# A change to a kernel

A Trainium2 kernel in Tile. Each change is traced through the code before it is run; then its result is given, and at the end why.

## The inputs

From the reference program:

~~~python
D_MODEL = 1024
BATCH = 1
SEQ = 1024
DEPTH = 2
CHUNK = 64
N_A_LAYERS = DEPTH // 2
N_B_LAYERS = DEPTH - N_A_LAYERS
GMLP_BLOCK = 128
GMLP_WIDTH = D_MODEL
GMLP_GROUPS = 8
GMLP_GROUP_DIM = GMLP_WIDTH // GMLP_GROUPS
N_HEADS = 16
HEAD_DIM = D_MODEL // N_HEADS
LEFT_CHUNKS = 8
BAND = (LEFT_CHUNKS + 1) * CHUNK
PAD = LEFT_CHUNKS * CHUNK
REL_CLIP = 128
REL_SIZE = 2 * REL_CLIP + 1
D_FF = ((8 * D_MODEL // 3 + 127) // 128) * 128
CONV_WIDTH = 3
EPS = 1e-6
NEG_INF = -1e30
kernel_name = "hybrid_gmlp_chunkattn_yoco_convffn"
_drawn_inputs = setup_inputs
def setup_inputs(seed: int = 0) -> dict:
    key = jax.random.key(seed)
    ks = jax.random.split(key, 20)
    nrm = lambda k, shape, s: jax.random.normal(k, shape, jnp.float32) * s
    gain = lambda k, shape: 1.0 + nrm(k, shape, 0.02)
    HD = N_HEADS * HEAD_DIM
    return {
        "x": nrm(ks[0], (BATCH, SEQ, D_MODEL), 1.0),
        "a_norm_g": gain(ks[1], (N_A_LAYERS, D_MODEL)),
        "a_w_in": nrm(ks[2], (N_A_LAYERS, D_MODEL, 2 * GMLP_WIDTH), D_MODEL ** -0.5),
        "a_v_norm_g": gain(ks[3], (N_A_LAYERS, GMLP_WIDTH)),
        "a_w_s": nrm(ks[4], (N_A_LAYERS, GMLP_GROUPS, GMLP_BLOCK, GMLP_BLOCK), GMLP_BLOCK ** -0.5),
        "a_b_s": 1.0 + nrm(ks[5], (N_A_LAYERS, GMLP_GROUPS, GMLP_BLOCK), 0.01),
        "a_w_out": nrm(ks[6], (N_A_LAYERS, GMLP_WIDTH, D_MODEL), GMLP_WIDTH ** -0.5),
        "kv_norm_g": gain(ks[7], (D_MODEL,)),
        "w_kv": nrm(ks[8], (D_MODEL, 2 * HD), D_MODEL ** -0.5),
        "b_norm_g": gain(ks[9], (N_B_LAYERS, D_MODEL)),
        "b_w_q": nrm(ks[10], (N_B_LAYERS, D_MODEL, HD), D_MODEL ** -0.5),
        "b_rel_bias": nrm(ks[11], (N_B_LAYERS, N_HEADS, REL_SIZE), 0.5),
        "b_w_o": nrm(ks[12], (N_B_LAYERS, HD, D_MODEL), HD ** -0.5),
        "f_norm_g": gain(ks[13], (DEPTH, D_MODEL)),
        "f_w_in": nrm(ks[14], (DEPTH, D_MODEL, 2 * D_FF), D_MODEL ** -0.5),
        "f_conv_w": nrm(ks[15], (DEPTH, CONV_WIDTH, 2 * D_FF), CONV_WIDTH ** -0.5),
        "f_conv_b": nrm(ks[16], (DEPTH, 2 * D_FF), 0.01),
        "f_w_down": nrm(ks[17], (DEPTH, D_FF, D_MODEL), D_FF ** -0.5),
        "final_norm_g": gain(ks[18], (D_MODEL,)),
    }
def setup_inputs(seed=0):
    import zlib
    import numpy as np
    out = dict(_drawn_inputs(seed))
    spreads = {}
    factors = {'a_norm_g': 2.825,
     'a_v_norm_g': 6.2,
     'a_b_s': 8.0,
     'kv_norm_g': 8.0,
     'b_norm_g': 8.0,
     'f_norm_g': 3.267,
     'f_conv_b': 6.822,
     'final_norm_g': 8.412,
     'b_rel_bias': 3.492}
    for name, (base, spread) in spreads.items():
        noise = np.random.default_rng([zlib.crc32(name.encode()), seed]).standard_normal(out[name].shape)
        drawn = base * np.exp(spread * noise) if base else spread * noise
        out[name] = __import__('jax').numpy.asarray(drawn.astype(out[name].dtype))
    for name, factor in factors.items():
        out[name] = (out[name] * factor).astype(out[name].dtype)
    return out
~~~

## The kernel

This version passes the check below. Parts that the changes do not touch are left out, as marked.

~~~python
from contextlib import ExitStack
import numpy as np
import concourse.bass as bass
import concourse.tile as tile
from concourse import mybir
from concourse._compat import with_exitstack
F32 = mybir.dt.float32
F32R = mybir.dt.float32r
AF = mybir.ActivationFunctionType
ALU = mybir.AluOpType
AX = mybir.AxisListType
PSUM = bass.MemoryType.PSUM
DRAM = bass.MemoryType.DRAM
P = 128
# ... lines 15 to 27 stand in the diff
C_CW = 48
C_CB = C_CW + 2 * 3 * 2 * NF
C_B256 = C_CB + 2 * 2 * NF
C_N = C_B256 + NH
def f32(ap):
    return ap.bitcast(F32)
@with_exitstack
def trunk(ctx: ExitStack, tc: tile.TileContext, x, a_win, a_wst, a_bs, a_wout, w_kv, w_q, w_o,
          f_win, f_wdown, bias, cst, consts, fgain, out):
    nc = tc.nc
    V, S, G = nc.vector, nc.scalar, nc.gpsimd
    ctx.enter_context(tc.manual_schedule(engines={mybir.EngineType.PE}))
    clock, pending, inside = [0.0], [], [False]
    def tick(n=H):
        clock[0] += max(n / 2400, 0.107) + 0.0025
        if inside[0]:
            return
        inside[0] = True
        while pending and pending[0][0] <= clock[0]:
            pending.pop(0)[2]()
        inside[0] = False
    def put_off(us, fn):
        pending.append((clock[0] + us, len(pending), fn))
        pending.sort(key=lambda e: e[0])
    def catch_up():
        while pending:
            pending.pop(0)[2]()
# ... lines 55 to 61 stand in the diff
        psum["ctx"] = ExitStack()
        psum["a"] = psum["ctx"].enter_context(tc.tile_pool(name="pj", bufs=bufs, space=PSUM, reuse_waits="tile"))
        psum["s"] = psum["ctx"].enter_context(tc.tile_pool(name="sm", bufs=4, space=PSUM, reuse_waits="tile"))
        psum["n"] = n
    def close_psum():
        psum["ctx"].close()
    def psA(name):
        return psum["a"].tile([P, psum["n"]], F32, tag="pj", name=name)
    def psS(name):
        return psum["s"].tile([P, H], F32, tag="sm", name=name)
# ... lines 72 to 80 left out
    G.memset(mhalf, -0.5)
    def col(c):
        return cc[:, c:c + 1]
    def split(hi, lo, src, eng=V):
        S.copy(hi, src)
        eng.tensor_tensor(lo, src, f32(hi), op=ALU.subtract)
    def mm3(ps, terms):
        n = len(terms)
        for i, (wh, wl, xh, xl) in enumerate(terms):
            nc.tensor.matmul(ps, wh, xh, start=i == 0, stop=False)
            tick(ps.shape[1])
            nc.tensor.matmul(ps, wl, xh, start=False, stop=False)
            tick(ps.shape[1])
# ... lines 94 to 100 stand in the diff
            G.tensor_tensor(raw, raw, cc[:, gain:gain + KD].unsqueeze(2).broadcast_to([P, KD, P]), op=ALU.mult)
        hi = pool.tile([P, KD, P], F32R, tag="whi", name="whi")
        lo = pool.tile([P, KD, P], F32R, tag="wlo", name="wlo")
        split(hi, lo, raw)
        return hi, lo
    def proj(ps, w, xs):
        for _ in products(ps, w, xs, range(KD), KD - 1):
            pass
    def products(ps, w, xs, ks, last):
        wh, wl = w
        n = ps.shape[1]
        for k in ks:
            while xs[k] is None:
                pending.pop(0)[2]()
            nc.tensor.matmul(ps, wh[:, k, :], xs[k][0], start=k == 0, stop=False)
            tick(n)
            yield
            nc.tensor.matmul(ps, wl[:, k, :], xs[k][0], start=False, stop=False)
            tick(n)
            yield
        for k in ks:
            nc.tensor.matmul(ps, wh[:, k, :], xs[k][1], start=False, stop=k == last)
            tick(n)
            yield
    class Halves:
        def __init__(self, tiles):
            self.tiles = [t.rearrange("p (k c) -> p k c", c=P) for t in tiles]
        def __getitem__(self, i):
            return self.tiles[i[1] // 4][i[0], i[1] % 4, i[2]]
    def load_w_y(src):
        raw = wr.tile([P, KD, P], F32, tag="raw", name="raw")
        nc.sync.dma_start(raw, src)
        ys = [new_y() for _ in range(2)]
        for i in range(2):
            split(*ys[i], raw.rearrange("p k c -> p (k c)")[:, halves[i]])
        return tuple(Halves(t) for t in zip(*ys))
    def rstd_of(ms, n, pool):
        v = pool.tile([P, NB], F32, tag="st", name="st")
        r = pool.tile([P, NB], F32, tag="st", name="st")
        V.tensor_scalar(v[:, :n], ms, EPS, None, op0=ALU.add)
        G.tensor_tensor(r[:, :n], v[:, :n], mhalf[:, :n], op=ALU.pow)
        return r
    def spread(r, pool):
        dg = pool.tile([P, 4, P], F32, tag="f", name="dg")
        V.tensor_tensor(dg, ident.unsqueeze(1).broadcast_to([P, 4, P]),
                        r[:, 0:4].unsqueeze(2).broadcast_to([P, 4, P]), op=ALU.mult)
        bc = psS("bc")
# ... lines 148 to 154 stand in the diff
            S.activation(a, h, AF.Square)
        else:
            sq = pool.tile([P, H], F32, tag="f", name="sq")[:, 0:h.shape[1]]
            S.activation(sq, h, AF.Square)
            (V if m % 2 else G).tensor_tensor(a, a, sq, op=ALU.add)
    def rstd_rows(acc, pool, n=4):
        pm = psS("pm")
        for i in range(n):
            for j in range(2):
                nc.tensor.matmul(pm[:, i:i + 1], acc[j][:, i * P:(i + 1) * P], mean1, start=j == 0, stop=j == 1)
        return rstd_of(pm[:, 0:n], n, pool)
    def new_y():
        return yp.tile([P, H], F32R, tag="yh", name="yh"), yp.tile([P, H], F32R, tag="yl", name="yl")
    def norm_tile(h, bc, k, gain, pool):
        y = pool.tile([P, H], F32, tag="f", name="y")
        if gain is None:
            V.tensor_tensor(y, h, bc, op=ALU.mult)
        else:
            V.scalar_tensor_tensor(y, h, col(gain + k), bc, op0=ALU.mult, op1=ALU.mult)
        yh, yl = new_y()
        split(yh, yl, y, V if k % 2 else G)
        return yh, yl
# ... lines 177 to 200 stand in the diff
        wsh = a1.tile([P, KD, P], F32R, name="wsh")
        wsl = a1.tile([P, KD, P], F32R, name="wsl")
        bsb = a1.tile([P, KD, P], F32, name="bsb")
        def load_x(t):
            hs = halves[t]
            st = a2.tile([P, 4], F32, tag="xst", name="xst")
            st2 = a2.tile([P, 4, 2], F32, tag="xst2", name="xst2")
            xs = []
            for i in range(4):
                x2 = []
                for j in range(2):
                    x2.append(a8.tile([P, H], F32, tag="x", name="xt"))
                xs.append(x2)
# ... lines 214 to 221 left out
            def part(k):
                hk = h[k][:, hs]
                yh, yl = ys[t][k] = new_y()
# ... lines 225 to 235 left out
        def first_rstd(r):
            rb = a2.tile([P, H], F32, tag="rb", name="rb")
            S.copy(rb, spread(r, npl))
            return rb
        def gate(ys, rb, w):
# ... lines 241 to 256 left out
            for g in range(KD):
# ... lines 258 to 266 left out
                put_off(2.2, lambda g=g, vT=vT: value(g, vT))
            gs = [None] * KD
            def spatial(g, u):
                vn = npl.tile([P, H], F32, tag="f", name="vn")
                V.tensor_tensor(vn.rearrange("p (n c) -> p n c", c=P), vs[g].rearrange("p (n c) -> p n c", c=P),
                                vr[0][:, 0:4].unsqueeze(2).broadcast_to([P, 4, P]), op=ALU.mult)
                vh = a2.tile([P, H], F32R, tag="vh", name="vh")
                vl = a2.tile([P, H], F32R, tag="vl", name="vl")
                split(vh, vl, vn)
                put_off(1.5 + 1.5 * (g == 0), lambda: mix(g, u, vh, vl))
            def mix(g, u, vh, vl):
                sp = psS("sp")
# ... lines 279 to 285 stand in the diff
                V.tensor_tensor(s, s, u, op=ALU.mult)
                gh = yp.tile([P, H], F32R, tag="yh", name="gh")
                gl = yp.tile([P, H], F32R, tag="yl", name="gl")
                split(gh, gl, s)
                gs[g] = (gh, gl)
            for g in range(KD):
                w = load_w(a_win[g])
                ps = psA("ups")
                proj(ps, w, ys)
                u = a2.tile([P, H], F32, tag="u", name="u")
                V.tensor_tensor(u, ps, rb[0], op=ALU.mult)
                S.activation(u, u, AF.Gelu_apprx_tanh)
                put_off(5.0 if g == 0 else 0, lambda g=g, u=u: spatial(g, u))
# ... lines 299 to 309 stand in the diff
        ys = [[None] * KD, [None] * KD]
        load, transpose, part, stats = load_x(0)
        rb0, rb1 = [], []
        with tc.manual_schedule(engines={mybir.EngineType.Activation, mybir.EngineType.DVE}):
            load(0)
            for k in range(4):
                transpose(k, psA("xT"))
            for k in range(4):
                part(k)
            w = load_w(a_win[KD])
# ... lines 320 to 326 left out
        def load_ws():
            wsf = wr.tile([P, KD, P], F32, tag="raw", name="wsf")
# ... lines 329 to 331 left out
            split(wsh, wsl, wsf)
        put_off(15, load_ws)
        gs = gate(ys[0], rb0, w)
        load, transpose, part, stats = load_x(1)
        load(0)
        load(1)
        catch_up()
        r1 = stats()
        for k in range(KD):
            put_off(2.0 * k, lambda k=k: (transpose(k, psS("xT")), part(k)))
        put_off(16, lambda: rb1.append(first_rstd(r1)))
        acc = out_a(0, gs)
# ... lines 344 to 453 stand in the diff
    h_ctx.close()
    LAST = KD - 1
    os_ = [[None] * KD, [None] * KD]
    rows = [(slice(0, 64), slice(64, P)), (slice(64, P), slice(0, 64))]
    def psO(name):
        return psum["a"].tile([P, H], F32, tag="po", name=name)
    def psP(name):
        return psum["a"].tile([P, H], F32, tag="pr", name=name)
    def load_o(k, t):
# ... lines 463 to 468 stand in the diff
        QE, QS, KM, KS = ([b1.tile([P, T], F32R, name=f"{n}{c}") for c in range(2)] for n in ("qe", "qs", "km", "ks"))
        VH, VL = ([b1.tile([P, NB, P], F32R, name=f"{n}{c}") for c in range(2)] for n in ("vh", "vl"))
        for c in range(2):
            own, oth = rows[c]
            for tl, off, tag in ((QE[c], P, "o"), (KM[c], P + T, "den")):
                for hs in halves:
                    e = b2.tile([P, H], F32, tag=tag, name="e")
                    nc.sync.dma_start(e[oth], consts[oth, off + hs.start:off + hs.stop])
                    S.copy(tl[oth, hs], e[oth])
            G.memset(f32(VH[c][:, :, oth]), 1.0)
            G.memset(f32(VL[c][:, :, oth]), 0.0)
        parts = {}
        def operand(p, what, w, t):
            hs = halves[t]
            if t == 0:
                if what == "v":
                    parts[p, what] = [b1.tile([P, NB, 64], F32R, tag=f"v{n}", name=f"v{n}") for n in ("hi", "lo")]
# ... lines 486 to 495 stand in the diff
            if what == "q":
                S.mul(hi[:, hs], ps, 0.125)
                V.scalar_tensor_tensor(lo[:, hs], ps, 0.125, f32(hi[:, hs]), op0=ALU.mult, op1=ALU.subtract)
            elif what == "k":
                S.copy(hi[:, hs], ps)
                V.tensor_tensor(lo[:, hs], ps, f32(hi[:, hs]), op=ALU.subtract)
            else:
                vT = b2.tile([P, H], F32, tag="vT", name="vT")
                S.copy(vT, ps)
                put_off(1.2, lambda: transpose_v(vT, t, hi, lo))
        def heads():
            order = [(p, what) for p in range(1, KD) for what in ("q", "k", "v")]
            w = weights(*order[0])
            for n, (p, what) in enumerate(order):
                nw = weights(*order[n + 1]) if n + 1 < len(order) else None
# ... lines 511 to 513 left out
        def transpose_v(vT, t, hi, lo):
# ... lines 515 to 519 left out
            for c, vh, vl in ((0, VH[0][:, ns, 0:64], VL[0][:, ns, 0:64]), (1, hi[:, ns, :], lo[:, ns, :])):
                src = ptv[:, :, rows[c][0]]
# ... lines 522 to 534 left out
        class Max:
            def __init__(self, hd):
                self.hd, self.c = hd, hd % 2
                self.bt = b2.tile([P, 512], F32, tag="bias", name="bias")
                nc.sync.dma_start(self.bt, bias[hd])
                self.ma = b2.tile([P, NB], F32, tag="ma", name="ma")
                self.mb = b2.tile([P, NB], F32, tag="mb", name="mb")
            def block(self, b):
                c, bt, ma, mb = self.c, self.bt, self.ma, self.mb
                q = QE[c][:, b * P:(b + 1) * P]
                n2 = 1 if b == 0 else 2
                k0 = max(b - 4, 0)
                ps = psS("mx")[:, 0:n2 * P]
                nc.tensor.matmul(ps, q, KM[c][:, (b + 1 - n2) * P:(b + 1) * P], start=True, stop=True)
                tick(ps.shape[1])
                junk = b1.tile([P, 2 * P], F32, tag="junk", name="junk")
                V.tensor_tensor_reduce(junk[:, :n2 * P], ps, bt[:, 512 - n2 * P:512], 1.0, -3e38, op0=ALU.add, op1=ALU.max,
                                       accum_out=mb[:, b:b + 1])
                if b >= 2:
                    ps = psS("mx")[:, 0:(b - 1 - k0) * P]
                    nc.tensor.matmul(ps, q, KM[c][:, k0 * P:(b - 1) * P], start=True, stop=True)
                    tick(ps.shape[1])
                    V.reduce_max(ma[:, b:b + 1], ps, axis=AX.X)
                if b == NB - 1:
                    V.scalar_tensor_tensor(mb[:, 2:], ma[:, 2:], col(C_B256 + self.hd), mb[:, 2:], op0=ALU.add, op1=ALU.max)
# ... lines 560 to 566 left out
        class Head:
            def __init__(self, hd, bt, done):
                self.hd, self.c, self.bt, self.done = hd, hd % 2, bt, done
                self.po = [None, None]
                self.p = {}
# ... lines 572 to 601 left out
            def value(self, kb):
# ... lines 603 to 605 left out
                for t, (a, b) in enumerate(((q0, min(lo_end, H)), (max(q0, H), lo_end))):
# ... lines 607 to 612 left out
                    last = kb == (NB - 1 if t else 3)
# ... lines 614 to 621 left out
        class Pair:
            def __init__(self, p):
                self.p = p
                self.o, self.den = [None, None], [None, None]
            def done(self, c, t, po):
# ... lines 627 to 635 left out
                V.reciprocal(den, den)
                V.tensor_tensor(o, o, den, op=ALU.mult)
                if p == LAST:
                    oh = yp.tile([P, H], F32R, tag="yh", name="oh")
                    ol = yp.tile([P, H], F32R, tag="yl", name="ol")
                    split(oh, ol, o)
                    os_[t][p] = (oh, ol)
                    return
                oh = b1.tile([P, H], F32R, tag="oh", name="oh")
                ol = b1.tile([P, H], F32R, tag="ol", name="ol")
# ... lines 646 to 661 stand in the diff
            put_off(4.0 + 0.6 * b, lambda b=b: mx.block(b))
        put_off(10.5, mx.row)
        fill = heads()
        while pending:
            next(fill)
        def output(todo):
            for m, w, bank in todo:
                ps = bank("wo")
                yield from products(ps, w, os_[0], range(LAST), None)
                outs.append((m, w, ps))
        outs, head, waiting = [], None, []
        blocks = {2: (0, 1), 3: (2, 3), 4: (4, 5), 5: (6,), 6: (7,)}
        for s in range(NH * NB):
# ... lines 675 to 696 left out
            waiting.append((head, i))
# ... lines 698 to 703 left out
            if hd + 1 < NH:
                if i == 1:
                    mx = Max(hd + 1)
                for b in blocks.get(i, ()):
                    mx.block(b)
            if len(waiting) > LAG:
                h0, b = waiting.pop(0)
                h0.value(b)
            for _ in range(n - n // 2):
                next(fill, None)
            if i == NB - 1 and mx:
                mx.row()
        for h0, b in waiting:
            h0.value(b)
        for _ in fill:
            pass
# ... lines 720 to 752 stand in the diff
        c0, nt = pieces[n].start, (pieces[n].stop - pieces[n].start) // P
        if not fg:
            for j in range(2):
                fg.append(yp.tile([P, H], F32, tag="yl", name="fg"))
                nc.scalar.dma_start(fg[j], fgain[halves[j]].partition_broadcast(P))
        def means():
            r = rstd_rows(acc, npl, nt)
            for i in range(nt):
                for j in range(2):
                    put_off(0.6 * (2 * i + j), lambda i=i, j=j: rows(r, i, j))
        def rows(r, i, j):
            ts = slice(c0 + i * P, c0 + (i + 1) * P)
            ps = psS("fin")
            for k in range(4):
                nc.tensor.transpose(ps[:, k * P:(k + 1) * P], h[j * 4 + k][:, ts], ident)
            o = yp.tile([P, H], F32, tag="yh", name="o")
# ... lines 769 to 775 stand in the diff
    return w.reshape(KD, P, -1, P).transpose(2, 1, 0, 3)
def _cols(v):
    return v.reshape(-1, P).T
def _constants():
    c = np.zeros((P, P + 2 * T), np.float32)
    c[:, :P] = np.eye(P, dtype=np.float32)
# ... lines 782 to 818 left out
def kernel(**inputs):
# ... lines 820 to 823 left out
    for name, a in arrays_of(inputs).items():
        a = np.ascontiguousarray(a)
        arrays[f"in_{name}"] = a
        args.append(nc.dram_tensor(f"in_{name}", a.shape, mybir.dt.from_np(a.dtype), kind="ExternalInput").ap())
    args.append(nc.dram_tensor("out_0", (T, D), F32, kind="ExternalOutput").ap())
# ... lines 829 to 832 left out
~~~

## The check

Each version is built for the chip and then run in the instruction-level simulator with its race detector on. The run must end, and the outputs must be finite and agree with the reference within bounds. A version can fail by a data race, a semaphore race, a deadlock, NaN or inf, wrong values, a read of memory that it has not written, or a refusal by the build. The simulator fills memory that was never written with NaN and refuses most reads of bytes that still belong to an earlier tile. Tile gives a tile its slot at its first write; tiles of one tag take their slots in the order in which the code first writes them, while other ready work may be reordered; a deadlock over slots is found when the kernel is built.

## Change 1, to the kernel above

~~~diff
--- before.py
+++ after.py
@@ -15,13 +15,13 @@
 T = 1024
 D = 1024
 H = 512
+Q = 256
 KD = D // P
 NB = T // P
 FF = 2816
 NF = FF // P
 NH = 16
 LAG = 2
-GROUP = 2
 EPS = 1e-6
 NEG = -1e30
 C_AG, C_VG, C_KVG, C_BG, C_FG = 0, 8, 16, 24, 32
@@ -55,7 +55,6 @@
     cp = ctx.enter_context(tc.tile_pool(name="cp", bufs=1))
     yp = ctx.enter_context(tc.tile_pool(name="yp", bufs=16))
     wr = ctx.enter_context(tc.tile_pool(name="wr", bufs=3))
-    wp = ctx.enter_context(tc.tile_pool(name="wp", bufs=2))
     dp = ctx.enter_context(tc.tile_pool(name="dp", bufs=1, space=DRAM))
     psum = {}
     def open_psum(n, bufs):
@@ -94,7 +93,9 @@
         for i, (wh, wl, xh, xl) in enumerate(terms):
             nc.tensor.matmul(ps, wh, xl, start=False, stop=i == n - 1)
             tick(ps.shape[1])
-    def load_w(src, gain=None, pool=wp):
+    wps = []
+    def load_w(src, gain=None, pool=None):
+        pool = pool or wps[-1]
         raw = wr.tile([P, KD, P], F32, tag="raw", name="raw")
         nc.sync.dma_start(raw, src)
         if gain is not None:
@@ -148,7 +149,7 @@
         nc.tensor.matmul(bc, ones, dg.rearrange("p a b -> p (a b)"), start=True, stop=True)
         return bc
     def new_acc(pool):
-        return [pool.tile([P, H], F32, tag="acc", name="acc", bufs=4) for _ in range(2)]
+        return [pool.tile([P, H], F32, tag="acc", name="acc", bufs=2) for _ in range(2)]
     def square_sum(acc, h, m, pool):
         a = acc[m % 2][:, 0:h.shape[1]]
         if m < 2:
@@ -177,24 +178,105 @@
     def new_h(pool):
         return [pool.tile([P, T], F32, name=f"h{k}") for k in range(KD)]
     halves = [slice(0, H), slice(H, T)]
-    def norm(h, acc, t, gain, ys):
+    def norm(h, r, t, ys):
+        bc = spread(r, npl)
+        def tile_k(k):
+            ys[t][k] = norm_tile(h[k][:, halves[t]], bc, k, None, npl)
+        for k in range(KD):
+            put_off(0.9 * k, lambda k=k: tile_k(k))
+    L, R = slice(0, Q), slice(Q, H)
+    class Right:
+        def __init__(self, h, t, gain, temp):
+            self.h, self.hs, self.gain, self.temp = h, halves[t], gain, temp
+            self.d, self.b, self.t = {}, {}, {}
+        def scale(self, r):
+            self.bc = npl.tile([P, H], F32, tag="bc", name="bc", bufs=1)
+            S.copy(self.bc, spread(r, npl))
+        def put(self, k, src, names, eng):
+            y = new_y()
+            split(*y, src, eng)
+            for n, c in zip(names, (L, R)):
+                self.d[n, k] = tuple(a[:, c] for a in y)
+        def first(self, k):
+            y = [self.temp(i) for i in range(2)]
+            for i in range(2):
+                V.scalar_tensor_tensor(y[i], self.h[k + 4 * i][:, self.hs], col(self.gain + k + 4 * i), self.bc,
+                                       op0=ALU.mult, op1=ALU.mult)
+            tb, t3 = self.temp(2), self.temp(3)
+            V.tensor_tensor(tb[:, L], y[0][:, R], y[0][:, L], op=ALU.subtract)
+            V.tensor_tensor(tb[:, R], y[1][:, R], tb[:, L], op=ALU.subtract)
+            G.tensor_tensor(t3[:, L], y[1][:, R], y[0][:, R], op=ALU.subtract)
+            G.tensor_tensor(t3[:, R], y[1][:, L], tb[:, R], op=ALU.subtract)
+            if k % 2 == 0:
+                self.b[k // 2] = new_y()
+            b = tuple(a[:, R if k % 2 else L] for a in self.b[k // 2])
+            split(*b, y[0][:, L])
+            self.d["B11", k] = b
+            self.put(k, tb, ("T1", "T2"), V)
+            self.t[k] = y[1], t3
+        def second(self, k):
+            y1, t3 = self.t.pop(k)
+            self.put(k, y1, ("B21", "B22"), V)
+            self.put(k, t3, ("T3", "T4"), G if k % 2 else V)
+        def get(self, name, k):
+            while (name, k) not in self.d:
+                pending.pop(0)[2]()
+            return self.d[name, k]
+    def left(src, pool):
+        raw = []
+        for a in src:
+            raw.append(wr.tile([P, KD, P], F32, tag="raw", name="raw"))
+            nc.sync.dma_start(raw[-1], a)
+        (a11, a12), (a21, a22) = ([a.rearrange("p k c -> p (k c)")[:, hs] for hs in halves] for a in raw)
+        d = {}
+        def new(x, y, op):
+            r = pool.tile([P, H], F32, tag="s", name="s", bufs=3)
+            G.tensor_tensor(r, x, y, op=op)
+            return r
+        def put(name, src, eng=V):
+            hi, lo = (pool.tile([P, H], F32R, tag=n, name=n, bufs=8) for n in ("uh", "ul"))
+            split(hi, lo, src, eng)
+            d[name] = tuple(a.rearrange("p (k c) -> p k c", c=P) for a in (hi, lo))
+        s1 = new(a21, a22, ALU.add)
+        put("A11", a11)
+        s2 = new(s1, a11, ALU.subtract)
+        put("S2", s2)
+        put("S1", s1)
+        s3 = new(a11, a21, ALU.subtract)
+        put("A12", a12)
+        s4 = new(a12, s2, ALU.subtract)
+        put("S3", s3)
+        put("A22", a22, G)
+        put("S4", s4, G)
+        return d
+    def block(ps, a, right, name, start=True):
+        wh, wl = a
+        y = [right.get(name, k) for k in range(4)]
+        for k in range(4):
+            nc.tensor.matmul(ps, wh[:, k, :], y[k][0], start=start and k == 0, stop=False, skip_group_check=True)
+            tick(Q)
+            nc.tensor.matmul(ps, wl[:, k, :], y[k][0], start=False, stop=False, skip_group_check=True)
+            tick(Q)
+        for k in range(4):
+            nc.tensor.matmul(ps, wh[:, k, :], y[k][1], start=False, stop=k == 3, skip_group_check=True)
+            tick(Q)
+    def ahead(h, acc, gain, temp):
+        right, rs = Right(h, 0, gain, temp), []
         def means():
-            r = rstd_rows(acc, npl)
-            def scale():
-                bc = spread(r, npl)
-                def tile_k(k):
-                    ys[t][k] = norm_tile(h[k][:, halves[t]], bc, k, gain, npl)
-                for k in range(KD):
-                    put_off(0.9 * k, lambda k=k: tile_k(k))
-            put_off(2.5, scale)
+            rs.append(rstd_rows(acc, npl))
+            put_off(2.5, lambda: right.scale(rs[0]))
+            for k in range(4):
+                put_off(3.5 + 2.5 * k, lambda k=k: right.first(k))
         put_off(3.5, means)
+        return right, rs
     h_ctx = ExitStack()
     hp = h_ctx.enter_context(tc.tile_pool(name="hp", bufs=1, reuse_waits="tile"))
     npool_ctx = ExitStack()
     npl = npool_ctx.enter_context(tc.tile_pool(name="npl", bufs=4, reuse_waits="tile"))
     h = new_h(hp)
     open_psum(H, 4)
-    ysf = [[None] * KD, [None] * KD]
+    wp_ctx = ExitStack()
+    wps.append(wp_ctx.enter_context(tc.tile_pool(name="wp", bufs=2, reuse_waits="tile")))
     with tc.tile_pool(name="a1", bufs=1, reuse_waits="tile") as a1, \
             tc.tile_pool(name="a2", bufs=2, reuse_waits="tile") as a2, \
             tc.tile_pool(name="a8", bufs=8, reuse_waits="tile") as a8:
@@ -279,7 +361,7 @@
                 for i in range(4):
                     c = slice(i * P, (i + 1) * P)
                     mm3(sp[:, c], [(vh[:, c], vl[:, c], wsh[:, g, :], wsl[:, g, :])])
-                s = npl.tile([P, H], F32, tag="s", name="s", bufs=2)
+                s = a2.tile([P, H], F32, tag="s", name="s")
                 V.scalar_tensor_tensor(s.rearrange("p (n c) -> p n c", c=P), sp.rearrange("p (n c) -> p n c", c=P),
                                        col(C_VG + g), bsb[:, g, :].unsqueeze(1).broadcast_to([P, 4, P]),
                                        op0=ALU.mult, op1=ALU.add)
@@ -299,11 +381,12 @@
             return gs
         def out_a(t, gs):
             hs = halves[t]
-            acc = new_acc(npl)
             for m in range(KD):
                 w = load_w(a_wout[m])
                 ps = psA("ops")
                 proj(ps, w, gs)
+                if m == 0:
+                    acc = new_acc(npl)
                 V.tensor_tensor(h[m][:, hs], ps, h[m][:, hs], op=ALU.add)
                 square_sum(acc, h[m][:, hs], m, npl)
             return acc
@@ -344,110 +427,161 @@
         catch_up()
         gs = gate(ys[1], rb1, None)
         catch_up()
-        norm(h, acc, 0, C_FG, ysf)
+        right, rs = ahead(h, acc, C_FG, lambda i: a8.tile([P, H], F32, tag="v", name="t") if i % 2 else
+                          npl.tile([P, H], F32, tag="f", name="t"))
         acc = out_a(1, gs)
-        norm(h, acc, 1, C_FG, ysf)
+        put_off(3.5, lambda: rs.append(rstd_rows(acc, npl)))
+        for k in range(4):
+            right.second(k)
+    wp_ctx.close()
     close_psum()
-    open_psum(T, 2)
-    def ffn(l, h, ys, pieces, after):
-        with tc.tile_pool(name=f"f3_{l}", bufs=3, reuse_waits="tile") as f3:
-            def up(j):
-                cs = [part * NF + j for part in range(2)]
-                ps = [psA("aps") for _ in cs]
-                ws = [load_w(f_win[l, c]) for c in cs]
-                a = [f3.tile([P, T], F32, tag="a", name="a") for part in range(2)]
-                if j < NF - 1:
-                    gh, gl, dh, dl = (f3.tile([P, T], F32R, tag=n, name=n) for n in ("gh", "gl", "dh", "dl"))
-                    g2, d2 = ([(a[:, hs], b[:, hs]) for hs in halves] for a, b in ((gh, gl), (dh, dl)))
+    open_psum(H, 4)
+    def ffn(l, h, right, rs, pieces, after):
+        NP = NF // 2
+        with tc.tile_pool(name=f"f1_{l}", bufs=1, reuse_waits="tile") as f1, \
+                tc.tile_pool(name=f"f2_{l}", bufs=2, reuse_waits="tile") as f2, \
+                tc.tile_pool(name=f"f4_{l}", bufs=4, reuse_waits="tile") as f4:
+            carry = f1.tile([P, 2 * NF, 2], F32, name="carry")
+            G.memset(carry, 0.0)
+            order = [(t, q, part) for t in range(2) for q in range(NP) for part in range(2)]
+            def weights(u):
+                t, q, part = order[u]
+                c = part * NF + 2 * q
+                return left([f_win[l, c], f_win[l, c + 1]], f4)
+            def conv(c, C):
+                a = f4.tile([P, H], F32, tag="a", name="a")
+                cw = C_CW + (l * 3) * 2 * NF + c
+                S.activation(a, C[:, 2:], AF.Identity, bias=col(C_CB + l * 2 * NF + c), scale=col(cw + 2 * 2 * NF))
+                for d in (1, 2):
+                    V.scalar_tensor_tensor(a, C[:, 2 - d:2 - d + H], col(cw + (2 - d) * 2 * NF), a, op0=ALU.mult, op1=ALU.add)
+                return a
+            def new_c(c):
+                C = f2.tile([P, H + 2], F32, tag=f"c{c % 2}", name="c")
+                G.tensor_copy(C[:, 0:2], carry[:, c, :])
+                return C
+            def keep(c, C):
+                G.tensor_copy(carry[:, c, :], C[:, H:])
+            groups = {}
+            def down_w(q, i):
+                raw = wr.tile([P, 2, H], F32, tag="raw", name="draw")
+                nc.sync.dma_start(raw, f_wdown[l, 2 * q * P:(2 * q + 2) * P, halves[i]].rearrange("(j p) c -> p j c", p=P))
+                d = []
+                for j in range(2):
+                    d.append(tuple(f4.tile([P, H], F32R, tag=f"{n}{i}", name=n, bufs=2) for n in ("dh", "dl")))
+                    split(*d[j], raw[:, j, :], G if i else V)
+                return d
+            def down(t, q, m, c0=0, c1=H):
+                gs, ds = groups[t, q]
+                ps = psS("dps")[:, 0:c1 - c0]
+                ms = slice(m % 4 * P, (m % 4 + 1) * P)
+                mm3(ps, [tuple(a[:, ms] for a in ds[m // 4][j]) + tuple(a[:, c0:c1] for a in gs[j]) for j in range(2)])
+                hm = h[m][:, t * H + c0:t * H + c1]
+                V.tensor_tensor(hm, ps, hm, op=ALU.add)
+                return hm
+            late = []
+            def finish():
+                while late:
+                    late.pop(0)()
+            def unit(u, w, right, chunks):
+                t, q, part = order[u]
+                chunks = list(chunks)
+                def chunk():
+                    if chunks:
+                        down(*chunks.pop(0))
+                cs = [part * NF + 2 * q + i for i in range(2)]
+                C = [new_c(c) for c in cs]
+                x, y = psA("x")[:, L], psA("y")[:, L]
+                block(x, w["A11"], right, "B11")
+                p1, u2, u3 = (f1.tile([P, Q], F32, tag=n, name=n) for n in ("p1", "u2", "u3"))
+                S.copy(p1, x)
+                block(y, w["S2"], right, "T2")
+                V.tensor_tensor(u2, y, p1, op=ALU.add)
+                finish()
+                z = psA("z")[:, L]
+                block(z, w["S1"], right, "T1")
+                chunk()
+                block(x, w["A12"], right, "B21", start=False)
+                S.copy(C[0][:, 2:2 + Q], x)
+                block(y, w["S3"], right, "T3", start=False)
+                V.tensor_tensor(u3, y, p1, op=ALU.add)
+                V.tensor_tensor(C[1][:, 2 + Q:], z, u3, op=ALU.add)
+                chunk()
+                chunk()
+                v = psA("v")[:, L]
+                block(v, w["A22"], right, "T4")
+                V.tensor_tensor(C[1][:, 2:2 + Q], v, u3, op=ALU.add)
+                chunk()
+                def last():
+                    block(z, w["S4"], right, "B22", start=False)
+                    V.tensor_tensor(C[0][:, 2 + Q:], z, u2, op=ALU.add)
+                    if t == 0:
+                        for c, a in zip(cs, C):
+                            keep(c, a)
+                    convs[part] = [conv(c, a) for c, a in zip(cs, C)]
+                    if part == 1:
+                        gs = []
+                        for i, (a, b) in enumerate(zip(*convs)):
+                            S.activation(b, b, AF.Silu)
+                            V.tensor_tensor(a, a, b, op=ALU.mult)
+                            g = new_y() if i else tuple(f2.tile([P, H], F32R, tag=n, name=n) for n in ("gh", "gl"))
+                            split(*g, a, G)
+                            gs.append(g)
+                        groups[t, q] = gs, [down_w(q, 0)]
+                late.append(last)
+            convs = [None, None]
+            w = weights(0)
+            for u, (t, q, part) in enumerate(order):
+                if part == 0:
+                    chunks = [(t, q - 2, m) for m in range(4, 8)] if q >= 2 else []
                 else:
-                    g2, d2 = [None] * 2, [None] * 2
-                def conv(part, t0, t1):
-                    cw = C_CW + (l * 3) * 2 * NF + cs[part]
-                    p_, a_ = ps[part], a[part]
-                    S.activation(a_[:, t0:t1], p_[:, t0:t1], AF.Identity, bias=col(C_CB + l * 2 * NF + cs[part]),
-                                 scale=col(cw + 2 * 2 * NF))
-                    for d in (1, 2):
-                        b = max(t0, d)
-                        V.scalar_tensor_tensor(a_[:, b:t1], p_[:, b - d:t1 - d], col(cw + (2 - d) * 2 * NF), a_[:, b:t1],
-                                               op0=ALU.mult, op1=ALU.add)
-                def gated(t0, t1):
-                    hs = slice(t0, t1)
-                    S.activation(a[1][:, hs], a[1][:, hs], AF.Silu)
-                    V.tensor_tensor(a[0][:, hs], a[0][:, hs], a[1][:, hs], op=ALU.mult)
-                    if j == NF - 1:
-                        g2[t0 // H] = new_y()
-                        split(*g2[t0 // H], a[0][:, hs])
-                    else:
-                        split(gh[:, hs], gl[:, hs], a[0][:, hs])
-                def load_d():
-                    raw = wr.tile([P, D], F32, tag="raw", name="draw")
-                    nc.sync.dma_start(raw, f_wdown[l, j * P:(j + 1) * P, :])
-                    if j < NF - 1:
-                        split(dh, dl, raw)
-                    else:
-                        for i in range(2):
-                            d2[i] = new_y()
-                            split(*d2[i], raw[:, halves[i]])
-                if j in (0, NF - 1):
-                    for t in range(2):
-                        if t == 1 and j == NF - 1:
-                            load_d()
-                        for part in range(2):
-                            proj(ps[part][:, halves[t]], ws[part], ys[t])
-                            conv(part, t * H, t * H + H)
-                        gated(t * H, t * H + H)
-                else:
-                    for part in range(2):
-                        for t in range(2):
-                            proj(ps[part][:, halves[t]], ws[part], ys[t])
-                        conv(part, 0, T)
-                    gated(0, T)
-                if j < NF - 1:
-                    load_d()
-                return d2, g2
-            def down(group, m, hs):
-                ps = psS("dps")[:, 0:hs.stop - hs.start]
-                ms = slice(m % 4 * P, (m % 4 + 1) * P)
-                t = hs.start // H
-                ts = slice(hs.start - t * H, hs.stop - t * H)
-                mm3(ps, [tuple(d[:, ms] for d in d2[m // 4]) + tuple(g[:, ts] for g in g2[t]) for d2, g2 in group])
-                V.tensor_tensor(h[m][:, hs], ps, h[m][:, hs], op=ALU.add)
-            group, ready = [], None
-            for j in range(NF):
-                group.append(up(j))
-                if j == NF - 1:
-                    group = ready + group
-                elif ready and j < NF - 2:
+                    chunks = [(t, q - 1, m) for m in range(4)] if 1 <= q < NP - 1 else []
+                nw = weights(u + 1) if u + 1 < len(order) else None
+                unit(u, w, right, chunks)
+                w = nw
+                if part == 0 and q > 0:
+                    groups[t, q - 1][1].append(down_w(q - 1, 1))
+                if (q, part) != (NP - 1, 1):
+                    continue
+                down(t, q - 1, 0)
+                finish()
+                if t == 0:
+                    right = Right(h, 1, C_FG + l * KD, lambda i: f4.tile([P, H], F32, tag="a", name="t") if i % 2 else
+                                  npl.tile([P, H], F32, tag="f", name="t"))
+                    right.scale(rs[1])
+                    for k in range(4):
+                        put_off(3.0 * k, lambda k=k, r=right: (r.first(k), r.second(k)))
+                for m in range(1, KD):
+                    down(t, q - 1, m)
+                groups[t, q][1].append(down_w(q, 1))
+                for n, hs in enumerate(pieces):
+                    if hs.start // H != t:
+                        continue
+                    acc = new_acc(npl)
                     for m in range(KD):
-                        for hs in halves:
-                            down(ready, m, hs)
-                    ready = None
-                if len(group) == GROUP and j < NF - 1:
-                    group, ready = [], group
-            for n, hs in enumerate(pieces):
-                acc = new_acc(npl)
-                for m in range(KD):
-                    down(group, m, hs)
-                    square_sum(acc, h[m][:, hs], m, npl)
-                after(n, acc)
-    ysb = [[None] * KD, [None] * KD]
-    ffn(0, h, ysf, halves, lambda t, acc: norm(h, acc, t, None, ysb))
-    ys = ysb
+                        square_sum(acc, down(t, q, m, hs.start - t * H, hs.stop - t * H), m, npl)
+                    after(n, acc)
+    def weights(p, what, pool=None):
+        return load_w(w_q[p] if what == "q" else w_kv[p + (KD if what == "v" else 0)],
+                      C_BG if what == "q" else C_KVG, pool)
+    rb = []
+    def before_b(n, acc):
+        put_off(3.5, lambda: rb.append(rstd_rows(acc, npl)))
+        if n == 1:
+            catch_up()
+    ffn(0, h, right, rs, halves, before_b)
+    ys = [[None] * KD, [None] * KD]
     hsave = dp.tile([KD, P, T], F32, name="hsave")
     osave = dp.tile([2, KD, P, T], F32, name="osave")
-    def weights(p, what, pool=wp):
-        return load_w(w_q[p] if what == "q" else w_kv[p + (KD if what == "v" else 0)],
-                      C_BG if what == "q" else C_KVG, pool)
-    wv_ctx = ExitStack()
-    w2 = {"q": weights(0, "q"), "k": weights(0, "k"),
-          "v": weights(0, "v", wv_ctx.enter_context(tc.tile_pool(name="wv", bufs=1, reuse_waits="tile")))}
-    ps2, psv = psA("qk"), psA("v")
-    ps2 = {"q": ps2[:, 0:H], "k": ps2[:, H:T], "v": psv[:, 0:H]}
-    for what in "qkv":
-        proj(ps2[what], w2[what], ys[0])
-    proj(psv[:, H:T], w2["v"], ys[1])
-    wv_ctx.close()
-    catch_up()
+    with tc.tile_pool(name="wv", bufs=3, reuse_waits="tile") as wv:
+        ps2 = {}
+        w2 = {what: weights(0, what, wv) for what in "qkv"}
+        for t in range(2):
+            put_off(2.5 * t, lambda t=t: norm(h, rb[t], t, ys))
+        for t in range(2):
+            for what in "qkv":
+                ps2[what, t] = psA(what) if t == 0 or what == "q" else psS(what)
+                proj(ps2[what, t], w2[what], ys[t])
+        catch_up()
     for k in range(KD):
         nc.scalar.dma_start(hsave[k], h[k])
     npool_ctx.close()
@@ -463,6 +597,8 @@
         os_[t][k] = oh, ol = new_y()
         nc.sync.dma_start(f32(oh), osave[0, k, :, halves[t]])
         nc.sync.dma_start(f32(ol), osave[1, k, :, halves[t]])
+    wp_ctx = ExitStack()
+    wps.append(wp_ctx.enter_context(tc.tile_pool(name="wp", bufs=2, reuse_waits="tile")))
     with tc.tile_pool(name="b1", bufs=1, reuse_waits="tile") as b1, \
             tc.tile_pool(name="b2", bufs=2, reuse_waits="tile") as b2, \
             tc.tile_pool(name="b3", bufs=3, reuse_waits="tile") as b3:
@@ -486,10 +622,8 @@
                 else:
                     parts[p, what] = [b2.tile([P, T], F32R, tag=f"t{n}", name=f"t{n}") for n in ("hi", "lo")]
             hi, lo = parts[p, what]
-            if p == t == 0:
-                ps = ps2[what]
-            elif p == 0 and what == "v":
-                ps = psv[:, H:T]
+            if p == 0:
+                ps = ps2[what, t]
             else:
                 ps = psP("qkv")
                 yield from products(ps, w, ys[t], range(KD), LAST)
@@ -646,16 +780,13 @@
                 split(oh, ol, o)
                 nc.sync.dma_start(osave[0, p, :, halves[t]], f32(oh))
                 nc.sync.dma_start(osave[1, p, :, halves[t]], f32(ol))
-        def first(what, t):
-            for _ in operand(0, what, w2[what], t):
-                pass
-        for what, t in (("q", 0), ("k", 0), ("v", 0), ("v", 1)):
-            first(what, t)
+        for what in "qkv":
+            for t in range(2):
+                for _ in operand(0, what, None, t):
+                    pass
         catch_up()
         close_psum()
         open_psum(H, 2)
-        first("q", 1)
-        first("k", 1)
         stage(0)
         mx = Max(0)
         for b in range(NB):
@@ -720,33 +851,51 @@
         for _ in output(todo[3:]):
             pass
         catch_up()
+    wp_ctx.close()
     hp = ctx.enter_context(tc.tile_pool(name="hp2", bufs=1, reuse_waits="tile"))
     npl = ctx.enter_context(tc.tile_pool(name="npl2", bufs=4, reuse_waits="tile"))
     h = new_h(hp)
     for k in range(KD):
         nc.scalar.dma_start(h[k], hsave[k])
-    ys = [[None] * KD, [None] * KD]
-    with tc.tile_pool(name="wo", bufs=KD - 2, reuse_waits="tile") as wop:
-        ws = [w for _, w, _ in outs] + [load_w(w_o[m], pool=wop) for m in range(6, KD)]
-        for t in range(2):
-            acc = new_acc(npl)
-            for m in range(KD):
-                if t == 0 and m < len(outs):
-                    ps = outs[m][2]
-                    for _ in products(ps, ws[m], os_[0], [LAST], LAST):
-                        pass
-                    if m == 5:
-                        for k in range(LAST):
-                            load_o(k, 1)
-                        ws[2:6] = [load_w(w_o[i], pool=wop) for i in range(2, 6)]
-                else:
-                    ps = psP("wo")
-                    proj(ps, ws[m], os_[t])
-                V.tensor_tensor(h[m][:, halves[t]], ps, h[m][:, halves[t]], op=ALU.add)
-                square_sum(acc, h[m][:, halves[t]], m, npl)
-            norm(h, acc, t, C_FG + KD, ys)
+    with tc.tile_pool(name="wo", bufs=6, reuse_waits="tile") as wop, \
+            tc.tile_pool(name="w4", bufs=8, reuse_waits="tile") as w4:
+        first = {m: (w, ps) for m, w, ps in outs}
+        ws = {}
+        def residual(t, i, m, ps, acc):
+            hm = h[m][:, halves[t]]
+            V.tensor_tensor(hm, ps, hm, op=ALU.add)
+            square_sum(acc, hm, i, npl)
+        acc = new_acc(npl)
+        for i, m in enumerate((2, 3, 4, 5, 0, 1)):
+            if i < 4:
+                ws[(0, 1, 6, 7)[i]] = load_w(w_o[(0, 1, 6, 7)[i]], pool=wop)
+            w, ps = first[m]
+            for _ in products(ps, w if i < 4 else ws[m], os_[0], [LAST], LAST):
+                pass
+            residual(0, i, m, ps, acc)
+            if i == 3:
+                for k in range(LAST):
+                    load_o(k, 1)
+        for i, m in enumerate((6, 7)):
+            ps = psP("wo")
+            proj(ps, ws[m], os_[0])
+            residual(0, 6 + i, m, ps, acc)
+        right, rs = ahead(h, acc, C_FG + KD, lambda i: w4.tile([P, H], F32, tag="v", name="t") if i % 2 else
+                          npl.tile([P, H], F32, tag="f", name="t"))
+        order = (0, 1, 6, 7, 2, 3, 4, 5)
+        for i, m in enumerate(order):
+            if i < 4:
+                ws[order[4 + i]] = load_w(w_o[order[4 + i]], pool=wop)
+            ps = psP("wo")
+            proj(ps, ws[m], os_[1])
+            if i == 0:
+                acc = new_acc(npl)
+            residual(1, i, m, ps, acc)
+        put_off(3.5, lambda: rs.append(rstd_rows(acc, npl)))
+        for k in range(4):
+            right.second(k)
     close_psum()
-    open_psum(T, 2)
+    open_psum(H, 4)
     pieces = [slice(0, H), slice(H, H + 2 * P), slice(H + 2 * P, T)]
     fg = []
     def final(n, acc):
@@ -769,7 +918,7 @@
             V.scalar_tensor_tensor(o, ps, r[:, i:i + 1], fg[j], op0=ALU.mult, op1=ALU.mult)
             nc.sync.dma_start(out[ts, halves[j]], o)
         put_off(3.5, means)
-    ffn(1, h, ys, pieces, final)
+    ffn(1, h, right, rs, pieces, final)
     catch_up()
     close_psum()
 def _pack(w):
~~~

### Trace

1. Hunks in order.
- Constants: `Q = 256` added, `GROUP` removed.
- Kernel-long pool `wp` removed; `load_w` takes `wps[-1]`.
- `acc` bufs 4 to 2.
- `norm` simplified; `Right`, `left`, `block`, `ahead` added: a seven-product 2x2 scheme for the up projection. Tags `bc`, `s` (3), `uh`/`ul` (8), `yh`/`yl` (16), `raw` (3).
- `wp` opened around phase A; `s` moves to `a2`; `new_acc` moved in `out_a`.
- `ffn` rewritten: PSUM `pj` 4 x [P,512], pools f1/f2/f4, `carry`.
- QKV for p=0: six PSUM tiles held (4 `pj`, 2 `sm`).
- `wp` reopened around attention and closed before the output projection; `wo` 6, `w4` 8.

2. Algebra. With `P1=A11·B11`, `u2=S2·T2+P1`, `u3=(S2T2+S3T3)+P1`. C11 = x after adding `A12·B21`. C12 = `z+u2` with z = S1T1+S4B22. C22 = `z+u3` with z = S1T1 only, read before `last()` adds S4B22. The code sets `T4 = B21 - T2`, so C21 = `v + u3` has the right sign. `T1=B12-B11`, `T2=B22-T1`, `T3=B22-B12`, S1..S4 match. The precision lost to the extra sums cannot be sized from the code; terms stay hi/lo split, so it should be small.

3. PSUM flags. x, y, z, v are separate `pj` tiles, each one bank, each opened by `start=start and k == 0`. Later `start=False` blocks add onto columns 0:256 whose bits remain set. The Trainium skill, PSUM — Partial Sum Buffer, states that `last_mm` has no effect and that a synchronised mid-group read is allowed. Rotation: unit u takes x,y,z,v; unit u+1's x and y reuse the slots of the old x and y, already read. `finish()` runs `last()` on old z before the new z is written. No cycle here.

4. Convolution. `C[:, 2:]` has tap 2, `C[:, 2-d:2-d+H]` tap 2-d. `carry` is zeroed, and `keep` stores `C[:, H:]`, the last two tokens, only at t=0; t=1 reads them. `c0`/`c1` have 2 slots: unit u+1 allocates before `last()` of u reads, two live at most. Closed.

5. Down products, NP = 11. Group q<=8: m 0..3 at (q+1, part 1), m 4..7 at (q+2, part 0). Group 8: (9,1) and (10,0). Group 9: excluded at (10,1) by `q < NP - 1`, then `down(t, q-1, 0)` and `range(1, KD)`. Group 10: the pieces loop. All covered. `groups[t, q-1]` is created by `finish()` inside unit (q,0), before `append(down_w(q-1, 1))`. Tag `dh0`, 2 slots: `down_w(q,0)` follows the m 0..3 chunks of q-1; at q=10 `finish()` writes `down_w(10,0)` before `down(t,9,1..3)` is traced, but those need only banks of `sm` and VectorE adds. Possible without a cycle, unless `dh0` split waits block them; Tile may reorder non-PE work.

6. `yh` count (16). `Right`: 2 for `b`, plus 3 per k = 14. In `ahead`, `first` takes 2+4 = 6 while `gs` of half 1 holds 8: 14. `second` adds 8 after `out_a` matmuls have freed `gs`. In `ffn`, 14 plus `new_y()` for g: groups q-1 and q, 2 live, 16. At (q,0) `finish()` writes group q-1's g while group q-2's is live until this unit's chunks; group q-3 is done. Fits exactly. At the t=0 end the old 14 are freed after `last()`.

7. `uh` (8 slots, 7 per unit). `weights(u+1)` is traced before `unit(u)`, while S4 of u-1 is live until `finish()`: 8 live. New puts wait for matmuls of unit u. Those matmuls need VectorE/ScalarE evacuations traced later (`S.copy(p1, x)`, `u2`), which are ready work that may be reordered. Release order A11, S2, S4(u-1), S1, A12, S3, A22 needs no new weight. `raw` first-write order: `down_w` in `last()` follows the two `left` raws, whose release needs all puts, including the last ones waiting for A22 of unit u. Does a chunk in unit u need that `down_w`? At (q,0), `finish()` loads `down_w(q-1,0)` into the third raw slot, freed earlier; chunks use `ds[1]` of q-2, loaded earlier. At (q,1) chunks use `down_w(q-1,0)`; loaded. No cycle found, though margins are zero.

8. `rb` indexing. `before_b(0)` puts off the append; `n == 1` calls `catch_up()`, so `rb[0]`, `rb[1]` exist. `rb[0]` is an `st` tile (4 slots): allocations rs0, rs1, rb0, rb1 take 2 each; v tiles free early, so it fits. `acc` for t=1 waits for `rstd_rows` of t=0, long done. In `out_a(1)`, `new_acc` comes after the first `proj` (24 ticks of about 0.216 = 5.2 > 3.5), so `means` is traced first.

9. `wp` closing. `w, ps = first[m]` uses `w` from `outs` for m = 2..5 after `wp_ctx.close()` and after the `b1..b3` block ends. Which pool holds those? `todo` stands in left-out lines. The earlier code kept `ws[0:2]` from the kernel-long `wp` and reloaded `ws[2:6]` after m=5, just before which `load_o(k, 1)` calls `new_y()`: this fits m=2..5 living in `yp` through `load_w_y`. The new code reloads 0, 1 and uses old `w` only for `i < 4`, consistent with this. The allocation itself is not printed.

10. `wo` slots (6). ws 0,1,6,7 take 4; 2,3 take 5 and 6; ws[4] at i=2 waits for ws[0], whose `proj` at i=0 precedes; ws[5] likewise on ws[1]. `yh` there: `os_[1]` 8, `first` 6, `os_[0]` 8 freed after m=6,7. Before that, `load_o(k,1)` adds 7 while `os_[0]` holds 8 and `os_[1][LAST]` 1, with the 8 weight tiles freed: 16. `first` tiles wait on `os_[0]` releases, earlier on PE. Closed by PE order.

11. PSUM across phases. The six `ps2` tiles are all consumed before `close_psum()`; `transpose_v` uses the remaining 2 `sm` slots or its left-out lines.

12. SBUF in `ffn`, per partition in KiB: yp 64, wr 12, hp 32, npl f 8 + acc 4 + bc 2 + st small; f4: s 6, uh/ul 32, a 8, dh/dl 16; f2: c 4 x 2080 B = 8.1, gh/gl 8; f1 3.2. Sum about 203.5, plus `cp` (left out, roughly 2.5 to 3): about 206.5 against about 208. The bytes of `cp` cannot be formed. In the output phase: 64+12+32+14+48 (wo)+16 (w4, 8 x 2) = 186, fine.

13. Operands. GpSimd lines in `left`, `first`, `keep`, `new_c` touch SBUF only. VectorE adds take one PSUM input each. `final`: `fg` 2 `yl` tiles and `o` tiles arrive at t=0 end while the new `Right` needs 14 plus g's 2: 18 `yl` wanted against 16. `fg[0..1]` stay live to the last piece. At t=1, 14 + 2 `fg` = 16, and g of group (1,0) needs a 17th `yl` in `split(*g, a, G)`. Release of any `Right` tile needs unit (1,10,1); `fg` release needs the last `rows`. Chunks at (1,1,1) on the manually ordered PE need that g. The `if not fg` lines sit in `final`, called at n=0 with `pieces[0].start // H == 0`, so during t=0. Previously all pieces ran after all up projections.

14. Weighing. Step 13 gives a slot cycle on every schedule: `yl` is full with tiles that free only after PE work queued behind matmuls needing a new `yl`. The close SBUF total of step 12 is only possible. The forecast is a deadlock found at build.

Verdict before the run: it deadlocks (chance of passing: 6 in 100).

### Result

The version deadlocked.

~~~text
DeadlockException: Deadlock detected!
Tile yl_23062 (needed by I-23064, InstTensorTensor from kernel.py::85) is waiting for a slot of tag 'yl' (without tag= or offset=, a tile's tag is its name) of pool 'yp' (bufs=16); all of that tag's slots are held by fg_22597, fg_22599, yl_22358, yl_22362, yl_22366, yl_22370, yl_22403, yl_22407, yl_22411, yl_22443, yl_22447, yl_22451, yl_22455, yl_22489, yl_22493, yl_22497.
Tile c_23575 (needed by I-23576, InstTensorCopy from kernel.py::460) is waiting for a slot of tag 'c0' of pool 'f2_1' (bufs=2); all of that tag's slots are held by c_23179, c_23361.
Tile c_23577 (needed by I-23578, InstTensorCopy from kernel.py::460) is waiting for a slot of tag 'c1' of pool 'f2_1' (bufs=2); all of that tag's slots are held by c_23181, c_23363.
Tile uh_23167 (needed by I-23169, InstTensorCopy from kernel.py::84) is waiting for a slot of tag 'uh' (without tag= or offset=, a tile's tag is its name) of pool 'f4_1' (bufs=8); all of that tag's slots are held by uh_22979, uh_22985, uh_22989, uh_22993, uh_23145, uh_23151, uh_23155, uh_23161.
Tile draw_23429 (needed by I-23430, InstDMACopy from kernel.py::467) is waiting for a slot of tag 'raw' of pool 'wr' (bufs=3); all of that tag's slots are held by raw_23141, raw_23321, raw_23323.
Tile s_23331 (needed by I-23332, InstTensorTensor from kernel.py::234) is waiting for a slot of tag 's' (without tag= or offset=, a tile's tag is its name) of pool 'f4_1' (bufs=3); all of that tag's slots are held by s_23159, s_23165, s_23325.
If the tiles on a line above must be live at the same time, raise bufs= for their tag or give some of them another tag.
  line 978, in kernel: with tile.TileContext(nc, schedule_with_timeline_sim=True) as tc:
~~~

## Trying a fix

Step 13 found this: on `yl`'s line, `fg_22597` and `fg_22599` hold two of the 16 slots and 14 `Right` tiles hold the rest, so `yl_23062` of the split at line 85 waits. The `c0`, `c1`, `uh`, `raw` and `s` lines queue behind it.

~~~diff
--- before.py
+++ after.py
@@ -898,11 +898,6 @@
     open_psum(H, 4)
     pieces = [slice(0, H), slice(H, H + 2 * P), slice(H + 2 * P, T)]
-    fg = []
     def final(n, acc):
         c0, nt = pieces[n].start, (pieces[n].stop - pieces[n].start) // P
-        if not fg:
-            for j in range(2):
-                fg.append(yp.tile([P, H], F32, tag="yl", name="fg"))
-                nc.scalar.dma_start(fg[j], fgain[halves[j]].partition_broadcast(P))
         def means():
             r = rstd_rows(acc, npl, nt)
@@ -916,5 +911,7 @@
                 nc.tensor.transpose(ps[:, k * P:(k + 1) * P], h[j * 4 + k][:, ts], ident)
             o = yp.tile([P, H], F32, tag="yh", name="o")
-            V.scalar_tensor_tensor(o, ps, r[:, i:i + 1], fg[j], op0=ALU.mult, op1=ALU.mult)
+            fg = npl.tile([P, H], F32, tag="f", name="fg")
+            nc.scalar.dma_start(fg, fgain[halves[j]].partition_broadcast(P))
+            V.scalar_tensor_tensor(o, ps, r[:, i:i + 1], fg, op0=ALU.mult, op1=ALU.mult)
             nc.sync.dma_start(out[ts, halves[j]], o)
         put_off(3.5, means)
~~~

With the gain loaded per row block into the rotating `f` tag, `yl` needs 14 `Right` tiles plus at most 2 gate tiles: 16 of 16. SBUF does not grow. New risk: four `f` slots shared with `sq`, which wait for `acc` in the last pieces; `rstd_rows` frees `acc` and precedes the rows on TensorE, so no cycle shows. The `o` tiles in `yh` are short-lived. Values or a race hidden by the deadlock remain the main doubt. Chance of passing: 77 in 100.

The patched version passed the check.

The run confirms that the patched version builds and its outputs pass; it was not run on a chip. The patch cures the fault: `final` no longer keeps a tile in `yl` from its first call to the last piece, and all of the change is kept. It gives up one resident gain in favour of 16 half-width loads. Besides `sq`, `dg` and the even `Right` temporaries share the `f` slots. No other printed place needs mending.

## Why change 1 failed

The rule, from the message and Tile's slot allocation: a tag has `bufs` slots, and a tile holds its slot until its last use.

The late tile is the low half of `g = new_y()` of group (1,0): its number follows those of the 14 `Right` tiles and of the two `fg` tiles, and this `g` is the first `yl` tile that the code makes after them. The `down` chunks of unit (1,1,1) read it and precede, in the manual PE order, what would free a holder.

The `fg` lines stood in the passing kernel too; there the pieces loop ran only after the last `up(j)`.

On a chip. The build stops while the instructions are being ordered, so no program exists and nothing reaches a chip.

The trace in hindsight. The forecast of a deadlock was right, and step 13 decided it. Its "18 `yl` wanted" counts two gate tiles at once; the cycle needs only the first of them, the 17th tile that the same step names.

One false figure, step 12: "f1 3.2"; three 1024 B tiles plus the 352 B `carry` make 3424 B, 3.3 KiB. Step 7 also overstates what frees the two `left` raws: `put("S4", s4, G)`, the put that waits for A22 of unit u, reads `s4` and no raw; the last put that reads a raw is `put("A22", a22, G)`, the sixth, which waits for S3 of unit u.

Steps 9, 10 and 11 and the `cp` size in step 12 rested on left-out lines. The patched version keeps the code behind them, and behind the doubts on precision (step 2), `dh0` (step 5) and `uh`/`raw` (step 7), so these close for the check. No second fault showed.

To carry over. When a loop reordering makes a callback run earlier, find the long-lived tiles it allocates in a shared tag. Recount that tag's slots over the longer lifetime, against the other tiles that stay live and the new ones the ordered PE work needs.
